# A change to a kernel

A Trainium2 kernel in raw Bass. Each change is traced through the code before it is run; then its result is given, and at the end why.

## The inputs

From the reference program:

~~~python
D_MODEL = 1024
BATCH = 1
SEQ = 512
DEPTH = 1
HEAD_DIM = 64
Q_BLOCK = 128
A_HEADS = 4
A_PATTERNS = ((128, 1), (512, 4), (2048, 16))
A_GROUPS = 3
A_WIDTH = A_HEADS * HEAD_DIM
B_HEADS = 4
B_WIDTH = B_HEADS * HEAD_DIM
IDX_HEADS = 4
IDX_DIM = 64
TOPK_MAX = 256
C_HEADS = 4
C_WIDTH = C_HEADS * HEAD_DIM
C_LORA_W = 32
C_LORA_A = 32
C_LORA_G = 64
C_LORA_V = 16
C_IN = 3 * C_WIDTH + C_LORA_W + C_LORA_A + C_LORA_G
C_GN_EPS = 64e-5
D_HEADS = 4
D_INNER = D_HEADS * HEAD_DIM
D_GROUPS = 2
D_STATE = 64
D_CONV = 4
D_CHUNK = 128
D_XBC = D_INNER + 2 * D_GROUPS * D_STATE
D_NORM_EPS = 1e-5
N_BRANCH = 4
BRANCH_WIDTH = 256
N_EXPERT_GROUPS = 4
EXPERTS_PER_GROUP = 8
N_EXPERTS = N_EXPERT_GROUPS * EXPERTS_PER_GROUP
TOP_K_EXPERTS = 2
D_EXPERT = 512
MOE_BLOCK = 128
LN_EPS = 1e-5
DEEPNORM_ALPHA = (2 * DEPTH) ** 0.25
DEEPNORM_BETA = (8 * DEPTH) ** -0.25
IN_WIDTH = sum(size for _, size in IN_SEGMENTS)
_first_inputs = first_inputs
_narrow_inputs = first_inputs
def setup_inputs(seed=0):
    out = dict(first_inputs(seed))
    for name, value in second_inputs(seed + 1).items():
        if name != "x":
            out[name + "_2"] = value
    return out
def setup_inputs(seed=0):
    import zlib
    import numpy as np
    out = dict(_drawn_inputs(seed))
    spreads = {}
    factors = {'ctx_2': 8.0,
     'c_ctx_2': 5.579,
     'b_ada_2': 8.0,
     'g_attn_2': 8.0,
     'w_in_2': 3.884,
     'g_qa_2': 8.0,
     'w_uq_2': 8.0,
     'g_kva_2': 8.0,
     'w_ukv_2': 6.491,
     'g_mla_q_2': 8.0,
     'g_mla_k_2': 8.0,
     'g_na_q_2': 8.0,
     'g_na_k_2': 8.0,
     'rpb_2': 8.0,
     'w_mla_o_2': 6.539,
     'w_na_o_2': 4.628,
     'w_out_2': 3.965,
     'g_mlp_2': 6.758}
    for name, (base, spread) in spreads.items():
        noise = np.random.default_rng([zlib.crc32(name.encode()), seed]).standard_normal(out[name].shape)
        drawn = base * np.exp(spread * noise) if base else spread * noise
        out[name] = jnp.asarray(drawn.astype(out[name].dtype))
    for name, factor in factors.items():
        out[name] = (out[name] * factor).astype(out[name].dtype)
    return out
~~~

## The kernel

This version passes the check below. Parts that the changes do not touch are left out, as marked.

~~~python
from contextlib import ExitStack
import concourse.bass as bass
from concourse import mybir
F32 = mybir.dt.float32
I32 = mybir.dt.int32
U32 = mybir.dt.uint32
ALU = mybir.AluOpType
ACT = mybir.ActivationFunctionType
AX = mybir.AxisListType.X
P = 128
BANK = 512
BANKS = 8
T = 512
TT = T // P
D = 1024
DK = D // P
HD = 64
RING = 4
# ... lines 19 to 49 left out
        self.dest, self.gate, self.expert, self.order = dest, gate, expert, order
class Group:
    def __init__(self, pe, evac, on, tile=None, after=(), needs=(), other=None, pool="", reads=(), dma=False, into=None):
        self.dma, self.awaited, self.into, self.bank = dma, None, into, None
        self.pe, self.evac, self.on, self.tile, self.other = pe, evac, on, tile, other
        self.after, self.needs, self.pool, self.reads = tuple(after), tuple(needs), pool, tuple(reads)
class Entry:
    def __init__(self, head, parts, n, turns, masks=None):
        self.head, self.parts, self.n, self.turns, self.masks = head, parts, n, turns, masks
# ... lines 59 to 63 left out
class Signals:
    def __init__(self, nc, stage):
        self._nc, self._stage, self._made = nc, stage, {}
    def __getitem__(self, name):
        if name not in self._made:
            self._made[name] = self._nc.alloc_semaphore(name=f"{self._stage}_{name}")
# ... lines 70 to 79 left out
        self.eng, self.sem, self.n = eng, sem, 0
# ... lines 81 to 100 left out
class Weights:
    def __init__(self, nc, ring, tiles, slots, held, groups_done):
        self.bufs = [ring[:, i, :] for i in range(RING)]
        self.tiles, self.groups_done = tiles, groups_done
        self.slot, self.prior, self.turn = [], [], []
# ... lines 106 to 115 left out
        self.landed = [nc.alloc_semaphore(name=f"weights_landed{s}") for s in range(1 + max(max(x) for x in slots))]
        self.issued, self.taken = 0, 0
        self.last_group = {}
# ... lines 119 to 121 left out
    def load(self, sp):
        while self.issued < len(self.tiles):
# ... lines 124 to 131 left out
            if self.prior[i] is not None:
                sp.wait_ge(self.groups_done, self.last_group[self.prior[i]])
            k = view.shape[1] // len(parts)
            for x, part in enumerate(parts):
                sp.dma_start(view[:, x * k:(x + 1) * k, :], part).then_inc(self.landed[self.slot[i]], 16)
            self.issued += 1
    def arrived(self, pe, i):
        pe.wait_ge(self.landed[self.slot[i]], 16 * self.turn[i])
# ... lines 140 to 143 left out
def group(pe, evac, on, tile=None, after=(), needs=(), other=None, pool="", reads=(), dma=False, into=None):
    return Group(pe, evac, on, tile, after, needs, other, pool, reads, dma, into)
def spread(groups, work):
    out, done = [], 0
# ... lines 148 to 151 left out
        done = upto
# ... lines 153 to 156 left out
def products(M, name, groups, tiles=0, pools=ALL_BANKS, extra=None):
    nc, W = M.nc, M.weights
    sig, base = Signals(nc, name), M.groups
    then = (extra or {}).get("then", {})
# ... lines 161 to 163 left out
    made = []
    for g in groups:
        if g.dma:
            g.landed = g.awaited or sig[f"landed{sum(x.dma for x in groups[:groups.index(g)])}"]
# ... lines 168 to 199 left out
    with nc.Block() as block:
# ... lines 201 to 210 left out
        def _(pe):
            seen = -1
            for g in made:
# ... lines 214 to 221 left out
                g.pe(pe, g.bank).then_inc(W.groups_done, 1)
            if "tensor" in then:
                then["tensor"](pe, over)
        def mover(eng, on):
            link = Chain(eng, sig["chain_" + on])
            for g in groups:
# ... lines 228 to 230 left out
                for r in g.reads:
                    eng.wait_ge(W.groups_done, base + r.number + 1)
                if g.dma:
                    g.evac(eng, None, link).then_inc(g.landed, 16)
                elif g.pe:
                    eng.wait_ge(W.groups_done, base + g.number + 1)
# ... lines 237 to 239 left out
            for g in groups:
                if g.dma and g.on == on and g.awaited is None:
# ... lines 242 to 261 left out
def move(eng, out, in_, scale=None):
    if on_scalar(eng):
        return eng.activation(out, in_, ACT.Copy, scale=1.0 if scale is None else scale)
# ... lines 265 to 271 left out
def column_groups(M, tile, c0, width, xT, out, on="v", scale=None, rows=T, evac=None, needs=()):
# ... lines 273 to 277 left out
        def pe(pe_, bank, r0=r0, n=n):
            return matmuls(pe_, bank[0:width, 0:n],
                           [(w[:, j, c0:c0 + width], xT[:, j, r0:r0 + n]) for j in range(k)])
        def ev(eng, bank, link, r0=r0, n=n):
            if evac:
                return evac(eng, bank[0:width, 0:n], link, r0, n)
            return move(eng, out[:, r0:r0 + n], bank[0:width, 0:n], scale)
        groups.append(group(pe, ev, on, tile, needs=needs))
    return groups
def row_groups(M, tile, c0, width, xT, outs, on="vs", rows=T, evac=None, needs=()):
# ... lines 288 to 291 left out
        def pe(pe_, bank, t=t):
            return matmuls(pe_, bank[:, 0:width],
                           [(xT[:, j, t * P:(t + 1) * P], w[:, j, c0:c0 + width]) for j in range(k)])
        def ev(eng, bank, link, t=t):
            if evac:
                return evac(eng, bank[:, 0:width], link, t)
            return move(eng, outs(t), bank[:, 0:width])
        groups.append(group(pe, ev, on[t % len(on)], tile, needs=needs))
    return groups
def transposes(M, src, dst, rows, cols, on="vs", evac=None, needs=None):
# ... lines 302 to 309 left out
            def ev(eng, bank, link, j=j, t0=t0, n=n):
                if evac:
                    return evac(eng, bank[:, 0:n * P], link, j, t0, n)
                return move(eng, dst(j, t0, n), bank[:, 0:n * P])
# ... lines 314 to 316 left out
def attend(M, st, name, quads, heads, nk, chunks, bufs=None, pool="scores"):
    slots = 3
    S, PT = bufs or (st.sb(f"{name}_S", [P, slots, heads, nk]), st.sb(f"{name}_PT", [P, 2, 2, chunks, 2 * P]))
# ... lines 320 to 364 left out
        def ev(dve, _, link):
            link(dve.reciprocal(scale[:, i % 4, :], total[:, i % 4, :]))
            for e, entry in enumerate(steps[i][2]):
                s = S[:, i % slots, e, 0:entry.n]
                last = dve.tensor_scalar(s, s, scale[:, i % 4, e:e + 1], None, ALU.mult)
            return last
# ... lines 371 to 401 left out
        done = [g for i in range(N) if steps[i][0] == q for g in turned[i]]
# ... lines 403 to 416 left out
        now = []
# ... lines 418 to 436 left out
    link = Chain(pool, st.sig["made"])
# ... lines 438 to 440 left out
        link(pool.affine_select(out=ap, in_=ap, compare_op=op, fill=fill_value, base=0, pattern=pattern,
                                channel_multiplier=1))
# ... lines 443 to 451 left out
    nc, link = M.nc, Chain(pool, sig["windows"])
    def keep(ap, pattern, base, cm, fill_value):
        link(pool.affine_select(out=ap, in_=ap, compare_op=ALU.is_ge, fill=fill_value, base=base,
                                pattern=pattern, channel_multiplier=cm))
# ... lines 456 to 477 left out
    x_rows = M.mixed[:, :, :, :].rearrange("p i k n -> p (i k n)").rearrange("p (t d) -> p t d", t=TT)
# ... lines 479 to 486 left out
    gs = transposes(M, lambda t, j: x_rows[:, t, j * P:(j + 1) * P],
                    lambda j, t0, n: M.xT[:, j, t0 * P:(t0 + n) * P], TT, DK)
# ... lines 489 to 493 left out
    gs[0].pe = first_pe
# ... lines 495 to 511 left out
    gs = []
# ... lines 513 to 515 left out
        def ev(eng, bank, link, r0, n, g=g, x=x, dst=dst, scale=scale):
            out = dst[:, x, :]
            if g:
                c = 4 if g == 1 else 16
                out, bank = class_order(out, g), bank.rearrange("p (i c) -> p i c", c=c)
            return move(eng, out, bank, scale)
# ... lines 522 to 541 left out
    gs, done = [], []
# ... lines 543 to 588 left out
    gs, out, in_ = [], [[], []], []
# ... lines 590 to 625 left out
    ready = []
# ... lines 627 to 635 left out
    gs, weighed = [], []
    scales, turns = [], []
    for h in range(A_H):
        def scale(dve, _, link, h=h):
# ... lines 640 to 663 left out
        def weigh(pe, bank, pair=pair):
# ... lines 665 to 681 left out
        weighed.append(group(weigh, lambda eng, bank, link, pair=pair: move(eng, oT[:, pair, :], bank), "v",
                             needs=turns[h - 1] + turns[h]))
# ... lines 684 to 687 left out
    gs = []
# ... lines 689 to 695 left out
    def both(pe, bank):
        for j in range(DK):
            for half in (0, HD):
                last = pe.matmul(bank[half:half + HD, :], w[:, j, 0:HD], M.xT[:, j, :], start=j == 0, stop=j == DK - 1)
        return last
# ... lines 701 to 723 left out
        def choose(dve, _, link, t=t, n=n):
# ... lines 725 to 741 left out
        S = big[:, 0:A_H * A_COLS].rearrange("p (h n) -> p h n", h=A_H)
# ... lines 743 to 805 left out
        link = Chain(pool, st.sig["masks"])
# ... lines 807 to 809 left out
        def both(dst, m):
            for p0 in (0, CH):
                link(pool.tensor_copy(dst[p0:p0 + CH, :], m[p0:p0 + CH, p0:p0 + CH]))
# ... lines 813 to 834 left out
def gate_and_out(M, t0, n, xT, oT, merged, sg, tmp, used, halves, gate_fn=None):
# ... lines 836 to 869 left out
    out, done = [], 0
# ... lines 871 to 875 left out
        done = upto
# ... lines 877 to 884 left out
        upper = sf.sb("upper", [P, P])
# ... lines 886 to 919 left out
    A, sig, W = M.A, st.sig, M.weights
# ... lines 921 to 947 left out
    operands, ready = rwkv_operands(M, pc, mu, mix, steps, cols, lora, heads, pair, reset, r_hat, a_hat, b_hat, k_hat,
                                    rk, decay, ends, g_rows, bonus)
# ... lines 950 to 956 left out
        def pe_corners(pe, bank, par=par):
# ... lines 958 to 964 left out
        outer.append(group(pe_corners, lambda eng, bank, link, par=par: eng.tensor_tensor(
            MT[:, par, :, :, :].rearrange("p t h n -> p (t h) n"), bank.rearrange("p (x n) -> p x n", n=CH),
            corner[:, :].unsqueeze(1).to_broadcast([P, 8, CH]), ALU.mult), "v", needs=ready, after=ready))
# ... lines 968 to 978 left out
                def ev(eng, bank, link, dst=dst, par=par, t2=t2, mask=mask):
                    return eng.tensor_tensor(
                        dst[:, par, t2:t2 + 2, :, :].rearrange("p t h n -> p (t h) n"),
                        bank.rearrange("p (x n) -> p x n", n=P),
                        mask[:, :].unsqueeze(1).to_broadcast([P, 4, P]), ALU.mult)
                outer.append(group(pe_, ev, "v", needs=ready, after=ready))
    made = tuple(rows + outer)
# ... lines 986 to 995 left out
    late = [[g] for g in ssm.projections(t0 + 6, inverted)]
    a, b = 9, 20
    gs = woven(operands, fill[:a]) + woven([rows[i:i + 2] for i in range(0, 12, 2)] + [outer], []) \
# ... lines 999 to 1028 left out
        def pe_gates(pe, bank, i=i):
# ... lines 1030 to 1034 left out
        gated.append(group(pe_gates, lambda act, bank, link, i=i: act.activation(
            g_rows[:, 2 * i:2 * i + 2, :].rearrange("p t n -> p (t n)"), bank, ACT.Copy), "s", needs=(lows,)))
# ... lines 1037 to 1087 left out
    ready = (hatted, bonused, *gated)
# ... lines 1089 to 1098 left out
    def product(q, left, right, ev, on, needs, after=()):
        def pe_(pe, bank):
            for x in range(8):
                for p0 in (0, CH):
                    at = slice(p0, p0 + CH)
                    last = pe.matmul(bank[at, x * CH:(x + 1) * CH], left[at, 8 * q + x, :],
                                     eye[at, :] if right is None else right[at, 8 * q + x, :], start=True, stop=True)
            return last
        return group(pe_, lambda eng, bank, link: ev(eng, bank.rearrange("p (x n) -> p x n", n=CH)), on, needs=needs,
                     after=after)
# ... lines 1109 to 1146 left out
        now = slice(c * CH, (c + 1) * CH)
        mine = state[:, par, :, :]
        def pe_u0(pe, bank, t=t, pb=pb, now=now, mine=mine):
# ... lines 1150 to 1156 left out
        def pe_u(pe, bank, t=t, pb=pb):
# ... lines 1158 to 1163 left out
        def pe_y(pe, bank, t=t, pb=pb, now=now, mine=mine):
# ... lines 1165 to 1176 left out
        def fade(dve, _, link, par=par, c=c):
# ... lines 1178 to 1186 left out
        def pe_state(pe, bank, t=t, pb=pb):
# ... lines 1188 to 1194 left out
        def advance(dve, bank, link, par=par, c=c):
# ... lines 1196 to 1218 left out
        yi, q, at = yh[:, 8 * i:8 * i + 8, :], sq.rearrange("p (h n) -> p h n", n=HD), slice(8 * i, 8 * i + 8)
# ... lines 1220 to 1229 left out
        after=(counted[i],)) for i in range(2)]
    def finish(dve, link, i):
        yi, at, rows = yh[:, 8 * i:8 * i + 8, :], slice(8 * i, 8 * i + 8), slice(2 * i, 2 * i + 2)
# ... lines 1233 to 1247 left out
        self.M, self.sig = M, st.sig
# ... lines 1249 to 1256 left out
        self.x_rows = work[:, 2048:3072].rearrange("p (t n) -> p t n", t=TT)
# ... lines 1258 to 1282 left out
        link = Chain(pool, self.sig["ssm_masks"])
        link(pool.memset(self.mask[:, :], 1.0))
        link(pool.affine_select(out=self.mask[:, :], in_=self.mask[:, :], compare_op=ALU.is_ge, fill=0.0,
                                base=0, pattern=[[1, P]], channel_multiplier=-1))
# ... lines 1287 to 1423 left out
    def finish(dve, _, link):
        link(dve.reciprocal(s[:, 1, :], s[:, 0, :]))
        link(dve.tensor_tensor(yg, yg, s[:, 1, :].unsqueeze(2).to_broadcast([P, 8, P]), ALU.mult))
        return dve.tensor_tensor(y[:, :, :], y[:, :, :], ssm.nw[:, :].unsqueeze(1).to_broadcast([P, TT, 256]), ALU.mult)
# ... lines 1428 to 1444 left out
                def ev(eng, bank, link, slot=slot, n=n, t=t, cols=cols):
                    if n == 0:
                        return eng.tensor_tensor(merged[:, t, cols], sg[:, slot, :], bank, ALU.mult)
                    link(eng.tensor_tensor(tmp[:, slot, :], sg[:, slot, :], bank, ALU.mult))
                    return eng.tensor_tensor(merged[:, t, cols], merged[:, t, cols], tmp[:, slot, :],
                                             ALU.add)
# ... lines 1451 to 1470 left out
            def ev(eng, bank, link):
                if n == 0:
                    return eng.tensor_tensor(merged[:, t, cols], s, bank, ALU.mult)
                link(eng.tensor_tensor(tmp[:, x, :], s, bank, ALU.mult))
                return eng.tensor_tensor(merged[:, t, cols], merged[:, t, cols], tmp[:, x, :], ALU.add)
# ... lines 1476 to 1505 left out
        def ev(eng, bank, link, j=j):
            both = bank.rearrange("p (k n) -> p k n", k=2)
            if evac is None:
                return move(eng, dst[:, j:j + 2, r * T // 2:(r + 1) * T // 2], both)
            link.post(evac(eng, dst[:, j, r * T // 2:(r + 1) * T // 2], both[:, 0, :], j))
            return evac(eng, dst[:, j + 1, r * T // 2:(r + 1) * T // 2], both[:, 1, :], j + 1)
# ... lines 1512 to 1516 left out
def row_sums(a, S, after=()):
    a11, a12, a21, a22 = a
    one = group(None, lambda dve, _, link: dve.tensor_tensor(S[0], a21, a22, ALU.add), "v", after=after)
    two = group(None, lambda dve, _, link: dve.tensor_tensor(S[1], S[0], a11, ALU.subtract), "v", after=(one,))
    three = group(None, lambda dve, _, link: dve.tensor_tensor(S[2], a11, a21, ALU.subtract), "v", after=after)
    four = group(None, lambda dve, _, link: dve.tensor_tensor(S[3], a12, S[1], ALU.subtract), "v", after=(two,))
# ... lines 1523 to 1534 left out
    def product(x, left, right, ev, on, needs, after=(), alone=False):
        return group(lambda pe, bank: matmuls(pe, bank, [(left[:, j, x * P:(x + 1) * P], right[:, j, :])
                                                         for j in range(half)]),
                     ev, on, ta if alone else max(ta, tb), other=None if alone else min(ta, tb), needs=needs, after=after)
# ... lines 1539 to 1642 left out
def mixer_out(M, merged, route):
    nc, A, C = M.nc, M.A, M.context
    with Stage(nc, "wout") as st:
# ... lines 1646 to 1649 left out
        S = four_sums(merged[:, :, :].rearrange("p t d -> p (t d)"))
# ... lines 1651 to 1882 left out
BLOCKS = PAIRS + QUADS
# ... lines 1884 to 1887 left out
def experts(M, route):
# ... lines 1889 to 1892 left out
    with Stage(nc, "moe") as st:
# ... lines 1894 to 1909 left out
        sections, load_ctx, loose, head = context_sections(M, sc, lambda i: index["ctx", i, 0])
# ... lines 1911 to 1954 left out
        def product(n, what, left, cols, chunks, evac, on, needs, after):
            tile = index[what, n, 0]
            if PAIRS <= n < BLOCKS:
                at = [index[what, n, q] for q in range(4)]
# ... lines 1959 to 1969 left out
        for n in range(BLOCKS + 1):
            i = n % 2
            gate = product(n, "gate", lambda k, i=i: xgT[:, i, k, :], full, DK,
# ... lines 1973 to 1989 left out
            if PAIRS <= n < BLOCKS:
                gs += gate[:2] + slots[0] + gate[2:] + slots[1] + up[:2] + slots[2] + up[2:]
                here, slots = slots[3], slots[4:]
            else:
                gs += gate + up
# ... lines 1995 to 2005 left out
        def gathers(pool):
            pool.wait_ge(M.context.sig["slots"], 16 * (1 + 2 * TT))
            pool.dma_start(idx[:, :], M.slot_token.rearrange("(p n) o -> p (n o)", p=P)).then_inc(sig["idx"], 16)
            pool.wait_ge(sig["idx"], 16)
            for n in range(BLOCKS + 1):
                if n >= 2:
                    pool.wait_ge(W.groups_done, base + turned[n - 2][1].number + 1)
                pool.indirect_dma_start(out=xg[:, n % 2, :], out_offset=None, in_=M.x1,
# ... lines 2014 to 2016 left out
        def store_last(act, _, link):
# ... lines 2018 to 2029 stand in the diff
    rows = slice(0, some) if n < PAIRS else slice(q * some, (q + 1) * some)
# ... lines 2031 to 2038 left out
def spare_experts(M, st, route, slot_rows, idx, xg, xgT, sg, h, hT, y, loose, main):
# ... lines 2040 to 2071 left out
    def tensor(pe, over):
        def product(out, left, w, chunks, done_):
            for half in range(w.shape[2] // BANK):
                last = matmuls(pe, out[:, half * BANK:(half + 1) * BANK],
                               [(left(k), w[:, k, half * BANK:(half + 1) * BANK]) for k in range(chunks)])
            last.then_inc(sig[done_], 1)
# ... lines 2078 to 2189 left out
TC = CTX // P
TA = (T + CTX) // P
MH, QK, NOPE, ROPE = 8, 96, 64, 32
# ... lines 2193 to 2197 left out
DFF = 4 * D
# ... lines 2199 to 2203 left out
LAYERS = 2
# ... lines 2205 to 2223 left out
def rms_groups(M, st, name, x, tiles, heads, d, gain=None, rope=None, made=None, load=None, out=None, share=None,
# ... lines 2225 to 2255 left out
    def turn(eng, link, t):
        oh = heads_of(out[:, t, :])
        for half in range(2):
            x1, x2 = (oh[:, :, NOPE + 16 * half + 8 * i:NOPE + 16 * half + 8 * (i + 1)] for i in range(2))
# ... lines 2260 to 2299 left out
class Ada:
# ... lines 2301 to 2324 left out
    def pair(self, M, tile, before, on="v"):
        n = self.made
        self.made += 1
        l, i, slot = n // 12, n % 12, n % 2
# ... lines 2329 to 2335 left out
        def turned(pe, bank):
            for x in range(4):
                last = pe.matmul(bank[:, 2 * x:2 * x + 2], rows[:, slot, x * P:(x + 1) * P], self.pick[:, :],
# ... lines 2339 to 2348 left out
        sums = group(quarters, lambda eng, bank, link: move(eng, rows[:, slot, :], bank), "s", tile, after=before)
        return sums, group(turned, biased, on, needs=(sums,))
def with_ada(M, gs, t0, n, on="v"):
    out, late = [], []
    for j in range(n):
        mine = [g for g in gs if g.tile == t0 + 3 * j]
        out += mine[:1] + late + mine[1:]
        before, late = (late[0:1], late[1:2]), []
        for x in range(2):
            if M.ada.made < 12 * LAYERS:
                sums, picked = M.ada.pair(M, t0 + 3 * j + 1 + x, before[x], on)
# ... lines 2360 to 2372 stand in the diff
        sig = st.sig
        g = st.sb("g", [P, 2 * LAYERS, DK])
        x_in = M.x_rows[:, :].rearrange("p (t d) -> p t d", d=D)
        yg = st.sb("yg", [P, 2, TT, D])
        x = yg[:, 0, :, :]
# ... lines 2378 to 2385 stand in the diff
                sp.dma_start(g[:, 2 * l, :], A["g_attn_2"][l]).then_inc(sig["small"], 16)
# ... lines 2387 to 2403 left out
        squares, done = rms_groups(M, st, "rms", x_in, TT, 1, D, made=made, out=x,
                                share=Squares([yg[:, 1, i, :] for i in range(2)]))
        turned = modulated(M, layers[0].mod, TT, x, layers[0].gain1, 0, hT, needs=[(a, *scales) for a in done],
                           by_row=True)
        stored = M.x_lat.rearrange("(c t b) d -> b c t d", b=2, t=TT)
        stores = [group(None, lambda act, _, link, b=b: act.dma_start(
# ... lines 2410 to 2412 left out
        sums, roots, lasts = [first[i] for i in (0, 2, 5, 8)], [first[i] for i in (1, 3, 6, 9)], [m[0] for m in made]
# ... lines 2414 to 2422 stand in the diff
        work += turned
        products(M, "norm_p", work, tiles=4, extra={"sync": load, "gpsimd": pool_work})
# ... lines 2425 to 2437 left out
    def ev(eng, bank, link, j, t0, n):
        dst = hT[:, j, t0 * P:(t0 + n) * P]
        if by_row:
            dst = dst.rearrange("p (c r) -> p r c", r=ROWS)
            bank = bank.rearrange("p (r c) -> p r c", r=ROWS)
        return scaled(eng, dst, bank, gain[:, j, s:s + 1], mod[:, shift + j, s:s + 1])
# ... lines 2444 to 2471 left out
def latent_attention(M, L, l, hT, y, sums):
    nc, A, half = M.nc, M.A, TILE // 2
    yT, work_rows = y[:, 0, :, :], y[:, 1, :, :].rearrange("p k n -> p (k n)")
    with Stage(nc, f"mla{l}") as st:
# ... lines 2476 to 2491 left out
        R = two_sums([qT_all[:, i * half:(i + 1) * half] for i in range(2)])
# ... lines 2493 to 2496 left out
        kT = kT_all[0:QK, :].rearrange("p (h n) -> p h n", h=MH)
# ... lines 2498 to 2505 stand in the diff
                                 bass.AP(A[name].tensor, t * WIN * TT * ROPE // 2,
                                         [[TT * ROPE // 2, WIN], [ROPE // 2, TT], [GRID_W * TT * ROPE // 2, 2],
# ... lines 2508 to 2512 left out
        context = [group(None, lambda pool, _, link: pool.dma_start(
# ... lines 2514 to 2518 left out
        parts, ends, _ = seven(M, t0, t0 + 1, a, S, made, R, p1,
# ... lines 2520 to 2542 left out
        for r in range(2):
            rows = slice(2 * r, 2 * r + 2)
            for name, x, n, chunks, of in (("ckv", ckv, KV_LORA, ckv_chunks, lambda t: (ends[t, 1],)),
# ... lines 2546 to 2555 stand in the diff
            return lambda eng, bank, link, j, a, n: scaled(
# ... lines 2557 to 2564 left out
            def ev(eng, bank, link):
                for j in range(2):
                    last = scaled(eng, ckvT[:, j, 2 * r * P:2 * (r + 1) * P], bank[:, 2 * j * P:2 * (j + 1) * P],
                                  g_col[:, 6 + j:7 + j])
                    if j == 0:
                        link.post(last)
                return last
# ... lines 2572 to 2575 left out
            def ev(eng, bank, link, t, x=x):
                b = bank.rearrange("p (h x n) -> p h x n", h=4, n=HD)
                kh = k[:, t, x * 4 * QK:(x + 1) * 4 * QK].rearrange("p (h n) -> p h n", n=QK)
                vh = v[:, t, x * 4 * HD:(x + 1) * 4 * HD].rearrange("p (h n) -> p h n", n=HD)
                link.post(move(eng, kh[:, :, 0:NOPE], b[:, :, 0, :]))
                link.post(move(eng, kh[:, :, NOPE:QK], k_r[:, t, :].unsqueeze(1).to_broadcast([P, 4, ROPE])))
                eng.wait_ge(link.sem, link.n)
                return move(eng, vh, b[:, :, 1, :])
# ... lines 2584 to 2635 left out
        def ev(eng, bank, link, x=x):
            for i in range(2):
                raw = bank[:, i * 2 * P:(i + 1) * 2 * P].rearrange("p (c r) -> p c r", r=ROWS)
                for kind, c, n in ((0, 8, 24), (1, 0, 32), (2, 0, 24)):
                    last = eng.tensor_tensor(
                        table[:, 2 * x + i, 2 * kind * P:2 * kind * P + n * ROWS].rearrange("p (c r) -> p c r", r=ROWS),
                        raw[:, c:c + n, :],
                        M.na_mask[:, kind, c:c + n].unsqueeze(2).to_broadcast([P, n, ROWS]), ALU.add)
            return last
# ... lines 2645 to 2787 left out
    def ev(eng, bank, link, t, half):
        cols = slice(half * BANK, (half + 1) * BANK)
        link(eng.tensor_tensor(bank, bank, gt[:, cols], ALU.mult))
        return eng.tensor_tensor(x[:, t, cols], x[:, t, cols], bank, ALU.add)
# ... lines 2792 to 2795 left out
    def ev(eng, bank, link):
        if on_scalar(eng):
            link(eng.activation(dst, bank, ACT.Relu))
            return eng.activation(dst, dst, ACT.Square)
        link(eng.tensor_scalar(dst, bank, 0.0, None, ALU.max))
        return eng.tensor_tensor(dst, dst, dst, ALU.mult)
# ... lines 2802 to 2820 left out
def first_product(M, t0, hT, hidden, sums, top, rest, gate):
# ... lines 2822 to 2824 left out
    S = [sums[:, i * size:(i + 1) * size].rearrange("p (k n) -> p k n", k=half) for i in range(2)]
# ... lines 2826 to 2834 left out
    def product(p, x, left, right, ev, on, needs, after=(), alone=False):
        def pe(pe_, bank):
            for h in range(2):
                c = (2 * x + h) * P
                last = matmuls(pe_, bank[:, h * rows:(h + 1) * rows],
                               [(left[:, j, c:c + P], right[:, j, :]) for j in range(half)])
            return last
        both = t0 + 2 * p, t0 + 2 * p + 1
        return group(pe, lambda eng, bank, link: ev(eng, bank.rearrange("p (c n) -> p c n", c=2), link), on,
                     both[0] if alone else both[1], other=None if alone else both[0], needs=needs, after=after)
# ... lines 2845 to 2847 left out
        def ev(dve, _, link):
            if i == 1:
                W.arrived(dve, t0 + 2 * p)
                W.arrived(dve, t0 + 2 * p + 1)
            return left_sum(i, link, dve, S, *a(p))
        return group(None, ev, "v", reads=reads, after=after)
    def right(i, after):
        def ev(dve, _, link):
            if i == 1:
                return dve.tensor_tensor(R[0], b[1], b[0], ALU.subtract)
            if i == 2:
                return dve.tensor_tensor(R[1], b[3], R[0], ALU.subtract)
            if i == 3:
                return dve.tensor_tensor(R[2], b[3], b[1], ALU.subtract)
            return dve.tensor_tensor(R[3], b[2], R[1], ALU.subtract)
# ... lines 2863 to 2868 left out
    for p in range(pairs):
# ... lines 2870 to 2893 left out
        if p == 0:
            r3, r4 = right(3, rest), right(4, (r2,))
# ... lines 2896 to 2921 left out
def second_product(M, t0, hidden, hT, gt, sums, x_rows, pieces, ended, gate):
    W = M.weights
    half, rows, size = DK // 2, T // 2, TILE // 2
    parts = DFF // D
    R = [sums[:, i * size:(i + 1) * size].rearrange("p (k n) -> p k n", k=half) for i in range(2)]
    S = [sums[:, (4 + i) * size // 2:(5 + i) * size // 2].rearrange("p (k n) -> p k n", k=half) for i in range(2)]
    free = [hT[:, k, :] for k in range(DK)] + [sums[:, 3 * size + i * BANK:3 * size + (i + 1) * BANK] for i in range(6)]
    order = ("1", "2", "5", "6", "7", "3", "4")
    V = {(n, x): free[2 * i + x] for i, n in enumerate(order) for x in range(2)}
# ... lines 2931 to 2935 left out
    def product(k, x, left, right, ev, on, needs, after=(), alone=False):
        return group(lambda pe, bank: matmuls(pe, bank, [(left[:, j, x * P:(x + 1) * P], right[:, j, :])
                                                         for j in range(half)]),
                     ev, on, t0 + 2 * k + (not alone), other=None if alone else t0 + 2 * k, needs=needs, after=after)
# ... lines 2940 to 2942 left out
    def last_left(after):
        a11, a12, a21, a22 = a(parts - 1)
        return group(None, lambda dve, _, link: dve.tensor_tensor(spare, a12, S[1], ALU.subtract), "v", after=after)
    def right(k, i, reads, after=()):
        def ev(dve, _, link):
            if i == 1:
                W.arrived(dve, t0 + 2 * k)
                W.arrived(dve, t0 + 2 * k + 1)
            return right_sum(i, link, dve, R, *b(k))
# ... lines 2952 to 2956 left out
    for k in range(parts):
        a11, a12, a21, a22 = a(k)
        b11, b12, b21, b22 = b(k)
        ends, now = k == parts - 1, {}
        def add(n, x, left, right, needs, then=None, after=()):
            v = V[n, x]
            def ev(eng, bank, link, k=k):
                if k == 0:
                    return move(eng, v, bank)
                total = eng.tensor_tensor(v, v, bank, ALU.add)
                if then is None:
                    return total
                link(total)
                return then(eng, link, x)
            now[n, x] = product(k, x, left, right, ev, "s" if k == 0 else "v", needs,
                                (before[n, x],) + tuple(after) if k else (), n in ("1", "2"))
            return now[n, x]
        def finish(dve, link, v, x, i, j):
            cols, out = slice(j * BANK, (j + 1) * BANK), x_rows[:, 2 * i + x, j * BANK:(j + 1) * BANK]
            link(dve.tensor_tensor(v, v, gt[:, cols], ALU.mult))
            return dve.tensor_tensor(out, out, v, ALU.add)
        def c11(dve, link, x):
            link(dve.tensor_tensor(V["2", x], V["2", x], V["1", x], ALU.add))
            return finish(dve, link, V["2", x], x, 0, 0)
        def u2(dve, link, x):
            link(dve.tensor_tensor(V["6", x], V["6", x], V["1", x], ALU.add))
            link.post(dve.tensor_tensor(V["3", x], V["3", x], V["5", x], ALU.add))
            link(dve.tensor_tensor(V["5", x], V["5", x], V["6", x], ALU.add))
            return dve.tensor_tensor(V["3", x], V["3", x], V["6", x], ALU.add)
        def c22(dve, link, x):
# ... lines 2987 to 3003 stand in the diff
        both("1", a11, b11, pieces[k])
        both("2", a12, b21, (), c11, lambda x: (now["1", x], *gate))
        both("5", S[0], R[0], (s1, r1))
# ... lines 3007 to 3011 left out
        both("6", S[1], R[1], (s2, r2), u2, lambda x: (now["1", x], now["5", x], before["3", x]))
# ... lines 3013 to 3015 left out
        r4 = right(k, 4, (now["6", 1],))
# ... lines 3017 to 3030 stand in the diff
        gs += [s1, r1]
        both("3", S[1], b22, (s4,), c12)
        s2 = left(k + 1, 2, (now["3", 1],), (s1,))
        gs.append(s2)
        both("4", a22, R[1], (r4,), c21)
# ... lines 3036 to 3042 stand in the diff
    work, scales = [], []
# ... lines 3044 to 3049 left out
def layer_output(M, layers, l, hT, y):
    L, last, W = layers[l], l == LAYERS - 1, M.weights
    with Stage(M.nc, f"out{l}") as st:
        hidden = st.sb("hidden", [P, DFF // P, T])
        sums = st.sb("sums", [P, 9 * BANK * 2])
        gt = st.sb("gt", [P, D])
        flat = hidden[:, :, :].rearrange("p k n -> p (k n)")
        t0 = W.taken
        R = two_sums([flat[:, i * TILE // 2:(i + 1) * TILE // 2] for i in range(2)])
        sg = flat[:, TILE:2 * TILE].rearrange("p (x i n) -> p x i n", x=2, i=4)
        S = four_sums(flat[:, 2 * TILE:3 * TILE])
# ... lines 3061 to 3069 left out
        blocks, free, used = merged_parts(M, t0, hT, yT, merged, S, made, R, p1, sg, tmp)
        gate1 = gate_row_groups(M, L.mod, 2 * DK, 0, gt)
# ... lines 3072 to 3075 left out
        def load_rows(act, t):
            if l:
                act.wait_ge(M.x_stored, 16 * TT)
            return act.dma_start(x[:, t, :], stream_rows(M, t))
# ... lines 3080 to 3084 left out
        parts = sg
        def done(dve, link, part, t, half):
# ... lines 3087 to 3090 left out
        out, ends, _ = seven(M, t0 + 6, t0 + 7, quarters, S, made, R, p1, lambda x_, i, j: parts[:, x_, 2 * i + j, :],
                             done, after=used, free=free)
# ... lines 3093 to 3098 left out
        def evac(eng, dst, bank, j):
            return scaled(eng, dst, bank, L.gain2[:, j, 0:1], L.mod[:, 3 * DK + j, 0:1])
# ... lines 3101 to 3105 left out
        gate2 = gate_row_groups(M, L.mod, 5 * DK, 0, gt, after=tuple(ends.values()))
        first, pieces, ended = first_product(M, t0 + 8, hT, hidden, sums, top2, rest2, gate2)
        first[0].after += tuple(key_saves)
        early, second, ready, now = second_product(M, t0 + 16, hidden, hT, gt, sums, x, pieces, ended, gate2)
# ... lines 3110 to 3114 left out
        stores = [group(None, lambda act, _, link, t=t: act.dma_start(target(t), x[:, t, :]), "s", after=ready[t],
                        dma=True) for t in range(TT)]
        if not last:
            for store in stores:
                store.awaited = M.x_stored
            nxt = layers[l + 1]
            xn2 = flat[:, 2 * BANK:2 * BANK + TILE].rearrange("p (t d) -> p t d", d=D)
            squares = Squares([flat[:, 2 * BANK + TILE + i * D:2 * BANK + TILE + (i + 1) * D] for i in range(2)])
# ... lines 3123 to 3129 stand in the diff
                            + work[1][0] + work[1][1] + rest)
        products(M, f"out_p{l}", gs + stores, tiles=24)
# ... lines 3132 to 3156 left out
def deep_order():
# ... lines 3158 to 3165 left out
    for n in range(PAIRS, BLOCKS):
        at = first_slot(n)
# ... lines 3168 to 3170 left out
    at = first_slot(BLOCKS)
    order += [("gate", BLOCKS, 0), ("up", BLOCKS, 0)] + here(at, at + 1) + [("down", BLOCKS, 0)]
    return order, places
def context_sections(M, st, tile):
# ... lines 3175 to 3186 left out
    S = rows[:, 0:3 * CTX].rearrange("p (s h n) -> p s h n", s=3, h=1)
# ... lines 3188 to 3221 left out
    def normed(name, l, i, n, made=None, wait=None):
        work, done = rms_groups(M, st, name, x, TC, 1, D, made=made, load=wait, out=xn, share=squares)
# ... lines 3224 to 3237 left out
            def ev(eng, bank, link, t, half=half):
                b = bank.rearrange("p (h x n) -> p h x n", h=4, n=HD)
                kh = k[:, t, half * 4 * QK:(half + 1) * 4 * QK].rearrange("p (h n) -> p h n", n=QK)
                vh = v[:, t, half * 4 * HD:(half + 1) * 4 * HD].rearrange("p (h n) -> p h n", n=HD)
                link(move(eng, kh[:, :, 0:NOPE], b[:, :, 0, :]))
                link(move(eng, kh[:, :, NOPE:QK], k_r[:, t, :].unsqueeze(1).to_broadcast([P, 4, ROPE])))
                return move(eng, vh, b[:, :, 1, :])
# ... lines 3245 to 3386 left out
        def ev(eng, bank, link, t, half=half):
            b = bank.rearrange("p (h x n) -> p h x n", h=4, n=HD)
            kh = k[:, t, half * 4 * QK:(half + 1) * 4 * QK].rearrange("p (h n) -> p h n", n=QK)
            vh = v[:, t, half * 4 * HD:(half + 1) * 4 * HD].rearrange("p (h n) -> p h n", n=HD)
            link.post(move(eng, kh[:, :, 0:NOPE], b[:, :, 0, :]))
            link.post(move(eng, kh[:, :, NOPE:QK], k_r[:, t, :].unsqueeze(1).to_broadcast([P, 4, ROPE])))
            eng.wait_ge(link.sem, link.n)
            return move(eng, vh, b[:, :, 1, :])
# ... lines 3395 to 3402 left out
def late_keys(M, st, early, late):
# ... lines 3404 to 3423 left out
    saves = [group(None, lambda act, _, link, dst=dst, src=src: act.dma_start(dst, src), "s", after=of, dma=True)
# ... lines 3425 to 3453 left out
def program(nc, A, out):
    M = Machine(nc, A, out)
    with ExitStack() as ctx:
        def sb(name, shape, dt=F32):
            return ctx.enter_context(nc.sbuf_tensor(name, shape, dt))
# ... lines 3459 to 3471 left out
        late = tiles[30:]
# ... lines 3473 to 3480 left out
        context = context_tiles(A)
        tiles += [context[i] for i in EARLY]
        slots += [(0, 1, 2, 4)] * (len(tiles) - len(slots))
        for what, n, q in deep_order()[0]:
            if what == "ctx":
                tiles.append(context[n])
# ... lines 3487 to 3497 left out
        slots += [tuple(range(RING))] * (len(tiles) - len(slots))
# ... lines 3499 to 3511 left out
        M.rpb_pad = [nc.dram_tensor(f"rpb_pad{l}", [MH * ROWS * RPB_RUN], F32).ap() for l in range(LAYERS)]
# ... lines 3513 to 3519 stand in the diff
        M.slot_token = nc.dram_tensor("slot_token", [P * NBLK, 1], I32).ap()
        M.y_slot = nc.dram_tensor("y_slot", [P * NBLK, D], F32).ap()
        M.route = route = Route(sb("dest", [P, 2, TT], I32), sb("gate", [P, 2, TT]), sb("expert", [1, SPARE + 1], I32),
# ... lines 3523 to 3528 left out
        with Stage(nc, "mixers") as st:
# ... lines 3530 to 3541 left out
            M.x_rows = M.ctx_kept.enter_context(nc.sbuf_tensor("x_rows", [P, TILE], F32, side="right"))
            with Stage(nc, "deep") as sd:
                W = M.weights
                W.bufs.append(M.x_rows[:, :])
                M.context = Context(M, sd)
# ... lines 3547 to 3587 left out
~~~

## The check

Each version is built for the chip and then run in the instruction-level simulator with its race detector on. The run must end, and the outputs must be finite and agree with the reference within bounds. A version can fail by a data race, a semaphore race, a deadlock, NaN or inf, wrong values, a read of memory that it has not written, or a refusal by the build. The simulator fills memory that was never written with NaN and refuses most reads of bytes that still belong to an earlier tile.

## Change 1, to the kernel above

~~~diff
--- before.py
+++ after.py
@@ -2018,12 +2018,17 @@
             store(act, BLOCKS)
             return act.activation(mark[:, :], M.ident[0:1, 0:1], ACT.Copy)
         gs.insert(gs.index(downs[1]) + 1, group(None, store_last, "s", after=downs))
+        kept = max(i for i in range(at) if W.slot[i] == RING)
+        def load_rows(sp):
+            sp.wait_ge(W.groups_done, W.last_group[kept])
+            for t in range(TT):
+                sp.dma_start(M.x_rows[:, t * D:(t + 1) * D], M.x1[t * P:(t + 1) * P, :]).then_inc(M.x_landed[t], 16)
         with Stage(nc, "rest") as sr:
             then = spare_experts(M, sr, route, slot_rows, idx, xg[:, 0, :],
                                  xg[:, 1, :].rearrange("p (k n) -> p k n", k=DK), sg[:, 0, :], h[:, 0, :],
                                  hT[:, 0, :], y[:, 0, :], loose, sig)
             products(M, "moe_main", gs, tiles=at - t0, pools=LONG_BANKS,
-                     extra={"sync": load_ctx, "gpsimd": gathers, "then": then})
+                     extra={"sync": load_ctx, "gpsimd": gathers, "late": load_rows, "then": then})
 def ranked(M, sp, w, n, q):
     ranks = (n - 1, n + PAIRS - 2)[q:q + 1] if n < PAIRS else [HEAVY - 2 + n - PAIRS + x * QUADS for x in range(4)]
     some = w.shape[2] // P // (1 if n < PAIRS else 4)
@@ -2360,13 +2365,6 @@
                 out.append(sums)
                 late.append(picked)
     return out + late
-ROWS_SAVED = 6
-def once_saved(M, g):
-    evac = g.evac
-    def ev(eng, bank, link):
-        eng.wait_ge(M.rows_saved, 16 * ROWS_SAVED)
-        return evac(eng, bank, link)
-    g.evac = ev
 def stream_norm(M, layers, hT):
     nc, A = M.nc, M.A
     with Stage(nc, "norm_in") as st:
@@ -2378,8 +2376,6 @@
         (low, low_work, keys, ups, values, saves), context_load = late_context(M, st)
         weighed, first, made, gather, combine_gains = combine_groups(M, st, x_in, yg, lambda t: M.x_landed[t])
         def load(sp):
-            for t in range(TT):
-                sp.dma_start(M.x_rows[:, t * D:(t + 1) * D], M.x1[t * P:(t + 1) * P, :]).then_inc(M.x_landed[t], 16)
             context_load(sp)
             combine_gains(sp)
             for l in range(LAYERS):
@@ -2414,9 +2410,6 @@
         low_s, low_v = [g for g in low_work if g.on == "s"], [g for g in low_work if g.on == "v"]
         work = ctx_turned + weighed + low + low_s + [sums[0], roots[0]] + low_v + keys + [*scales]
         save_nk, save_nv, save_v, save_k = saves
-        for save in saves + stores:
-            save.awaited = M.rows_saved
-        assert len(saves + stores) == ROWS_SAVED
         work += [sums[1], roots[1], lasts[0], squares[0], sums[2]] + ups[:3] + [roots[2], lasts[1]] + ups[3:]
         work += [sums[3], squares[1], roots[3], lasts[2], save_nk, save_v, save_k, scaled_[0], squares[2], lasts[3]]
         work += [values[0], scaled_[1], squares[3], scaled_[2], *stores, values[1], save_nv, scaled_[3]]
@@ -2498,8 +2491,6 @@
         t0 = M.weights.taken
         small_landed = st.sig["small"]
         def small(sp):
-            if l == 0:
-                sp.wait_ge(M.rows_saved, 16 * ROWS_SAVED)
             for i, name in enumerate(("rope_cos", "rope_sin")):
                 for t in range(TT):
                     sp.dma_start(rope[:, i, t, :, :],
@@ -2546,10 +2537,6 @@
                                            ("cq", q, Q_LORA, cq_chunks, lambda t: (ends[t, 0], ends[t, 1]))):
                 chunks.append(rms_groups(M, st, f"{name}{r}", x[:, rows, :], 2, 1, n, share=squares,
                                          made=[of(2 * r + t) for t in range(2)]))
-        if l == 0:
-            once_saved(M, context[0])
-            once_saved(M, made[0])
-            once_saved(M, parts[0][2])
         gs = context + made + sum(parts[:4], []) + [picked, summed] + parts[5] + ckv_chunks[0][0]
         gs += parts[4][0:1] + cq_chunks[0][0] + parts[4][1:] + ckv_chunks[1][0] + parts[6] + [rope_done]
         def low_columns(dst, col):
@@ -2987,17 +2974,15 @@
             link.post(dve.tensor_tensor(V["5", x], V["5", x], V["7", x], ALU.add))
             link(dve.tensor_tensor(V["7", x], V["7", x], V["6", x], ALU.add))
             link(dve.tensor_tensor(V["4", x], V["4", x], V["7", x], ALU.add))
-            return finish(dve, link, V["5", x], x, 1, 1)
+            return dve.tensor_tensor(V["5", x], V["5", x], gt[:, BANK:D], ALU.mult)
         def c12(dve, link, x):
-            return finish(dve, link, V["3", x], x, 0, 1)
-        def c21_before(dve, link, x):
-            out, v = x_rows[:, 2 + x, 0:BANK], V["4", x]
-            link(dve.tensor_tensor(v, v, gt[:, 0:BANK], ALU.mult))
-            return dve.tensor_tensor(out, out, v, ALU.add)
-        def c21(dve, bank, link, x):
-            out, v = x_rows[:, 2 + x, 0:BANK], V["4", x]
-            link(dve.tensor_tensor(v, bank, gt[:, 0:BANK], ALU.mult))
-            return dve.tensor_tensor(out, out, v, ALU.add)
+            return dve.tensor_tensor(V["3", x], V["3", x], gt[:, BANK:D], ALU.mult)
+        def joined(n, x, i, ready):
+            out = x_rows[:, 2 * i + x, BANK:D]
+            return group(None, lambda pool, _, link: pool.tensor_tensor(out, out, V[n, x], ALU.add), "g",
+                         after=(ready,))
+        def c21(dve, link, x):
+            return finish(dve, link, V["4", x], x, 1, 0)
         def both(n, left, right, needs, then=None, after=lambda x: ()):
             gs.extend(add(n, x, left, right, needs, then if ends else None, after(x) if ends else ())
                       for x in range(2))
@@ -3017,14 +3002,13 @@
         gs.append(r4)
         if ends:
             both("3", spare, b22, (s4,), c12, lambda x: (now["6", x],))
+            upper = [joined("3", x, 0, now["3", x]) for x in range(2)]
+            gs.extend(upper)
             both("7", S[0], R[0], (s3, r3), c22, lambda x: (now["6", x], before["4", x]))
-            begun = [group(None, lambda dve, _, link, x=x: c21_before(dve, link, x), "v", after=(now["7", x], *gate))
-                     for x in range(2)]
-            gs.extend(begun)
-            for x in range(2):
-                now["4", x] = product(k, x, a22, R[1], lambda dve, bank, link, x=x: c21(dve, bank, link, x), "v",
-                                      (r4,), (begun[x],))
-                gs.append(now["4", x])
+            lower = [joined("5", x, 1, now["7", x]) for x in range(2)]
+            gs.extend(lower)
+            now["joined", 0], now["joined", 1] = lower
+            both("4", a22, R[1], (r4,), c21, lambda x: (now["7", x],))
             break
         both("7", S[0], R[0], (s3, r3), c22)
         s1, r1 = left(k + 1, 1, (now["7", 1],)), right(k + 1, 1, (now["7", 1],))
@@ -3036,7 +3020,7 @@
         r2 = right(k + 1, 2, (now["4", 1],), (r1,))
         gs.append(r2)
         before = now
-    done = [(now["2", t], now["3", t]) if t < 2 else (now["7", t - 2], now["4", t - 2]) for t in range(TT)]
+    done = [(now["2", t], upper[t]) if t < 2 else (lower[t - 2], now["4", t - 2]) for t in range(TT)]
     return early, gs, done, now
 def halves_normed(M, st, name, x, made, xn, sq):
     made = [tuple(m) for m in made]
@@ -3123,7 +3107,7 @@
             work, scaled_ = halves_normed(M, st, "next", x, ready, xn2, squares)
             def evac(eng, dst, bank, j):
                 return scaled(eng, dst, bank, nxt.gain1[:, j, 0:1], nxt.mod[:, j, 0:1])
-            old = (now["7", 0], now["7", 1])
+            old = (now["joined", 0], now["joined", 1])
             top, rest = (half_transposes(M, xn2, hT, r, needs=scaled_[r], after=old, evac=evac) for r in range(2))
             tail = [gs.index(now["7", 0]), gs.index(now["4", 0])]
             gs[tail[0]:] = (work[0][0] + gs[tail[0]:tail[0] + 1] + work[0][1] + gs[tail[0] + 1:] + top
@@ -3513,7 +3497,6 @@
         M.weights = Weights(nc, ring, tiles, slots, held, nc.alloc_semaphore(name="groups_done"))
         M.scratch_L = nc.dram_tensor("scratch_L", [4, T], F32).ap()
         M.x_stored = nc.alloc_semaphore(name="x_stored")
-        M.rows_saved = nc.alloc_semaphore(name="rows_saved")
         M.x_landed = [nc.alloc_semaphore(name=f"x_landed{t}") for t in range(TT)]
         M.x1 = nc.dram_tensor("x1_rows", [T, D], F32).ap()
         M.x_lat = nc.dram_tensor("x_lat", [T, D], F32).ap()
~~~

### Trace

1. Hunks in order.
 - `experts`: new `kept`, `load_rows`; SP loads `M.x_rows` from `M.x1`, raises `M.x_landed[t]`, passed as `"late"`.
 - `ROWS_SAVED`, `once_saved` removed.
 - `stream_norm`: the same four loads removed from `load`; `awaited = M.rows_saved` and its assert removed.
 - `latent_attention`: the SP wait and the three `once_saved` calls removed for l = 0.
 - `second_product`: `c22` and `c12` end with the multiply by `gt[:, BANK:D]`; `joined` adds V["3"], V["5"] into `x_rows` on "g"; `c21_before` removed, `c21` uses `finish`; "4" goes through `both`.
 - `done` names `upper`, `lower`; `layer_output`'s `old` names the joined groups.
 - `program`: semaphore `rows_saved` removed.

2. Bytes of `M.x_rows` at the new load. `W.bufs.append(M.x_rows[:, :])` makes them ring buffer index 4, which is RING. Could the load overwrite a weight tile still in use? `kept` is the largest tile index below `at` with slot 4, and SP waits `groups_done >= last_group[kept]`. That is the ring's own reuse rule in `load`: `sp.wait_ge(self.groups_done, self.last_group[self.prior[i]])`. Earlier slot-4 tiles have lower counts, since PE matmuls complete in program order per the TensorE page of the Trainium skill.

3. Could a later tile be loaded into slot 4 over the rows? Deep tiles take `(0, 1, 2, 4)` by `slots += [(0, 1, 2, 4)]`; after them come slots `tuple(range(RING))`, which are 0 to 3. The lines between are partly left out, but the printed assignment leaves slot 4 out of the tail. `last_group` values are needed by `load` on the same engine too, so they are set before SP code is traced or along the same path.

4. Is `"late"` honoured by `products`? The SP block's lines 201 to 210 are left out, and no printed call uses that key. Were it ignored, `x_landed` would never rise and `combine_groups` would stall. The printed lines decide neither way; this stays an open risk, not a finding.

5. Do the `then` parts of the spare experts use `x_rows`? Their arguments are `xg`, `sg`, `h`, `hT`, `y`, `loose`. Which buffer holds their weights is left out. If it were slot 4, the row load would collide. No printed line shows it.

6. Source and counts. `M.x1` is already read in this stage by `indirect_dma_start(... in_=M.x1`, in the kernel before the change too, which passes, so its rows are likely complete when experts work. SP's own wait is on a PE group of this block. Each `x_landed[t]` gets exactly 16, one DMA per semaphore, as before; t runs 0 to 3. The readers still take `lambda t: M.x_landed[t]`. One semaphore per transfer means a wait for 16 is full arrival, which is the condition the DMA page of the Trainium skill gives.

7. Removed `rows_saved` waits. They were: SP in `small`, plus `context[0]`, `made[0]` and `parts[0][2]`. What they protected is four context saves and two `x_lat` stores in flight across the end of `norm_p`. Are they now covered? With `awaited` None, `g.landed = g.awaited or sig[f"landed{...}"]` gives each its own semaphore, numbered by the DMA groups ahead of it. At the mover's end, `if g.dma and g.on == on and g.awaited is None` selects exactly those six for the closing wait. The saves and the printed store use ACT, so ACT holds the block open until all land. The next stage then starts after them, and the four removed waits are covered. No remaining printed line names `rows_saved` or `once_saved`.

8. `c22`, last k = 3. The posted V5 += V7, then `link` on V7 and on V4, come before `V5 *= gt`. The old `finish` began with that same multiply, so its input ordering does not get weaker. Each `link` waits on the chain including the posted op. The returned multiply carries the group's completion.

9. `c12`: `add`'s `ev` does `link(total)` after V3 += bank, then V3 *= gt is returned. `joined("3", x, 0, now["3", x])` waits on that group and writes `x_rows[:, x, 512:1024]`; `joined("5", x, 1, now["7", x])` writes `x_rows[:, 2+x, 512:1024]`. These are the columns the old `finish(..., 0, 1)` and `(..., 1, 1)` wrote.

10. Pool legality. V["3", x] is free[10 + x], in `sums`; V["5", x] is free[4 + x], a row of `hT`; all fp32 SBUF, [128, 512], none in PSUM. Consecutive pool adds touch disjoint rows, each core in its own partitions, so the absence of a barrier between Q7 cores noted in the Trainium skill's GPSIMD page does not bite. The pool mover is printed only in part; `context` groups already run with a `pool` evac there. A non-DMA group returns an instruction for it to signal.

11. Do DVE and pool meet on `x_rows`? While pool adds to row 0, columns 512:1024, DVE may run the next product "7", which now writes only V tiles. `c21` writes columns 0:512 of rows 2 and 3; `c11` writes 0:512 of rows 0 and 1, earlier. The earlier attention add to the upper columns was by DVE; pool waits on the later DVE group now["3", x], whose completion follows it in the strict FIFO. Disjoint or ordered throughout.

12. "4" by `both`: `add` gives needs (r4,), after (before["4", x], now["7", x]); V4 += bank, `link`, V4 *= gt[:, 0:512], `link`, x_rows += V4. The old split computed V4·gt + bank·gt, equal apart from rounding. The gate was awaited by "2" on the same DVE queue earlier, and its groups come before.

13. Readers of finished rows. t = 0, 1: (now["2", t], upper[t]); t = 2, 3: (lower[t−2], now["4", t−2]). Each pair covers columns 0:512 and 512:1024, for the stores and for `halves_normed`. Both names are bound in the branch `if ends` before `break`.

14. Reuse of `hT`. V1, V2, V5, V6 fill free[0..7] = hT. The transposes of the next layer overwrite all of it, with `after=old`, now the two `lower` groups. lower[x] reads V5 after now["7", x], which includes the last V6 read. Both x appear, so pool's reads are done too. V3, V4, V7 lie in `sums`, not overwritten there.

15. Deadlock? List: upper0, upper1, work[0][0], now7-0, work[0][1], now7-1, lower0, lower1, now4-0, now4-1, top, work[1], rest. `work[0]` needs now2 and upper; upper needs now3, all earlier. `top` needs lower, which needs now7. Every dependency points backward in the list, so no cycle. `gs.index(now["4", 0])` still resolves.

16. Weighing. No printed fault. The riskiest new access is the SP write of `x_rows` during `moe_main`, closed by `sp.wait_ge(W.groups_done, W.last_group[kept])`; the unseen handling of `"late"` and the spare experts' buffers remain as doubt. The forecast is a pass.

Verdict before the run: it passes the check (chance of passing: 77 in 100).

### Result

The version passed the check.

## Why change 1 passed

A near version failed with a data race:

~~~text
RaceCondition: Single-core race (core 0)
WRITE(layers_hT) without proper synchronization with prior op READ(layers_hT) which is Pool instruction #285, but this WRITE is only synchronized with Pool instructions through #284.
Prior Instruction I-21901 :  PL TensorTensor wait:S[out_p0_moved_v]>=219 out=[dt.float32@layers_yT_set+2560:[[4096, 128], [1, 512]]] in=[dt.float32@layers_yT_set+2560:[[4096, 128], [1, 512]], dt.float32@layers_hT_set+2048:[[4096, 128], [1, 512]]] op=AluOpType.add  update:S[out_p0_moved_g]++1
[cut]
~~~

From that version to this one (the hunks that bear on the fault; 8 others are left out):

~~~diff
--- before.py
+++ after.py
@@ -3021,4 +3008,5 @@
             lower = [joined("5", x, 1, now["7", x]) for x in range(2)]
             gs.extend(lower)
+            now["joined", 0], now["joined", 1] = lower
             both("4", a22, R[1], (r4,), c21, lambda x: (now["7", x],))
             break
@@ -3120,5 +3108,5 @@
             def evac(eng, dst, bank, j):
                 return scaled(eng, dst, bank, nxt.gain1[:, j, 0:1], nxt.mod[:, j, 0:1])
-            old = (now["7", 0], now["7", 1])
+            old = (now["joined", 0], now["joined", 1])
             top, rest = (half_transposes(M, xn2, hT, r, needs=scaled_[r], after=old, evac=evac) for r in range(2))
             tail = [gs.index(now["7", 0]), gs.index(now["4", 0])]
~~~

The change hands the last add of `x_rows` columns `BANK:D` to Pool, so V["5", x] is now read after `now["7", x]` has ended. V["5", x] is `free[4 + x]`, a row of `hT`, and the next layer's `half_transposes` write `hT`. What keeps this right is `now["joined", 0], now["joined", 1] = lower` with `old = (now["joined", 0], now["joined", 1])`, since `old` is the `after` of both halves.

The near version had `old = (now["7", 0], now["7", 1])`. The Pool add named by the message reads `layers_hT_set+2048`, which is 4 × 512, so V["5", 0]. It writes `layers_yT_set+2560`, which is 2 × 1024 + 512, so row 2, upper half: it is `joined("5", 0, 1, ...)`, instruction #285. The write to `layers_hT` was ordered only through Pool #284, likely `upper[1]`, reached through the norm of rows 0 and 1; the writing instruction is not printed, likely a `top` transpose evacuation.

In the kernel before the change, waiting on `now["7", x]` was enough, because `c22` read V["5", x] on DVE inside that group through `finish`. The deciding rule comes from the code and the message: a compute instruction's write must be synchronized with every earlier read of its bytes by another engine's instruction. The other eight differing hunks are not shown; the two printed ones change exactly the wait that the message finds missing.

On a chip. No chip run of this version is shown, and a pass in the simulator leaves that open.

The trace in hindsight. Step 14 decided it: it names the two `lower` groups as the last readers of V5 in `hT` and `old` as the wait on them.

Step 3 is false in "Deep tiles take `(0, 1, 2, 4)`". That padding stands before the loop over `deep_order()[0]`, so it covers tiles up to the EARLY context ones; the printed lines do not settle the deep tiles' slots, which come from left-out lines or from the later padding with `tuple(range(RING))`.

Steps 4 and 5 rested on left-out lines and said so. Step 7's end-of-block wait rests on a loop whose body is left out, and step 6 on an unprinted range for `kept`. The pass settles, for the simulator, that `"late"` is honoured, that `x_landed` rises, and that neither the row load nor the removed `rows_saved` waits leave a reported race.

To carry over. When the final read of a scratch row moves from one engine's group to a new group on Pool, check that every later writer of that row is ordered after the new group and not only after the group that used to contain the read.
